# A change to a kernel

A Trainium2 kernel in Tile for eight cores. Each change is traced through the code before it is run; then its result is given, and at the end why.

## The inputs

From the reference program:

~~~python
D_MODEL = 1024
BATCH = 1
SEQ = 256
DEPTH = 1
DEC_BATCH = 1
DEC_SEQ = 512
PAST_LEN = 128
PLE_DIM = 256
N_ATTN_HEADS = 8
ATTN_HEAD_DIM = 64
ATTN_WIDTH = N_ATTN_HEADS * ATTN_HEAD_DIM
DILATED_PATTERNS = ((128, 1), (512, 4), (2048, 16))
REL_BUCKETS = 32
REL_MAX_DISTANCE = 1024
SSD_HEADS = 8
SSD_HEAD_DIM = 64
SSD_INNER = SSD_HEADS * SSD_HEAD_DIM
SSD_GROUPS = 2
SSD_STATE = 128
SSD_CONV = 5
SSD_CHUNK = 128
CONV_DIM = SSD_INNER + 2 * SSD_GROUPS * SSD_STATE
MIX_WIDTH = ATTN_WIDTH + SSD_INNER
IN_PROJ = 3 * ATTN_WIDTH + SSD_INNER + CONV_DIM + 2 * SSD_HEADS
PROJ_SPLITS = (ATTN_WIDTH, 2 * ATTN_WIDTH, 3 * ATTN_WIDTH, 3 * ATTN_WIDTH + SSD_INNER, 3 * ATTN_WIDTH + SSD_INNER + CONV_DIM)
N_EXPERTS = 16
EXPERT_FF = 2816
CAPACITY_FACTOR = 2
EPS = 1e-6
kernel_name = 'hybrid_dilated_ssd_expert_choice_encoder'
_drawn_inputs = setup_float32
def setup_float32(seed: int = 0) -> dict:
    key = jax.random.key(0)
    ks = jax.random.split(key, 24)
    f32 = jnp.float32
    nrm = lambda k, shape, scale: jax.random.normal(k, shape, f32) * scale
    gain = lambda k, shape: 1.0 + 0.05 * jax.random.normal(k, shape, f32)
    dt0 = jnp.exp(jax.random.uniform(ks[10], (DEPTH, 2, SSD_HEADS), f32, math.log(1e-3), math.log(1e-1)))
    return {
        'x_prompt': nrm(ks[0], (BATCH, SEQ, D_MODEL), 1.0),
        'x_sample': nrm(ks[1], (DEC_BATCH, DEC_SEQ, D_MODEL), 1.0),
        'p_prompt': nrm(ks[2], (DEPTH, BATCH, SEQ, PLE_DIM), 1.0),
        'p_sample': nrm(ks[3], (DEPTH, DEC_BATCH, DEC_SEQ, PLE_DIM), 1.0),
        'rel_bias': nrm(ks[4], (REL_BUCKETS, N_ATTN_HEADS), 0.2),
        'g_mix': gain(ks[5], (DEPTH, D_MODEL)),
        'w_in': nrm(ks[6], (DEPTH, D_MODEL, IN_PROJ), D_MODEL ** -0.5),
        'conv_w': nrm(ks[7], (DEPTH, SSD_CONV, CONV_DIM), SSD_CONV ** -0.5),
        'conv_b': nrm(ks[8], (DEPTH, CONV_DIM), 0.02),
        'dt_bias': dt0 + jnp.log(-jnp.expm1(-dt0)),
        'a_log': jnp.log(jax.random.uniform(ks[9], (DEPTH, 2, SSD_HEADS), f32, 1.0, 16.0)),
        'd_skip': gain(ks[11], (DEPTH, SSD_HEADS)),
        'g_ssd': gain(ks[12], (DEPTH, SSD_INNER)),
        'w_out': nrm(ks[13], (DEPTH, MIX_WIDTH, D_MODEL), MIX_WIDTH ** -0.5),
        'g_ffn': gain(ks[14], (DEPTH, D_MODEL)),
        'w_router': nrm(ks[15], (DEPTH, D_MODEL, N_EXPERTS), D_MODEL ** -0.5),
        'w_gate': nrm(ks[16], (DEPTH, N_EXPERTS, D_MODEL, EXPERT_FF), D_MODEL ** -0.5),
        'w_up': nrm(ks[17], (DEPTH, N_EXPERTS, D_MODEL, EXPERT_FF), D_MODEL ** -0.5),
        'w_down': nrm(ks[18], (DEPTH, N_EXPERTS, EXPERT_FF, D_MODEL), EXPERT_FF ** -0.5),
        'g_pg': gain(ks[19], (DEPTH, D_MODEL)),
        'w_pg': nrm(ks[20], (DEPTH, D_MODEL, D_MODEL), D_MODEL ** -0.5),
        'w_ple': nrm(ks[21], (DEPTH, PLE_DIM, D_MODEL), PLE_DIM ** -0.5),
        'g_ple': gain(ks[22], (DEPTH, D_MODEL)),
        'g_final': gain(ks[23], (D_MODEL,)),
    }
def setup_float32(seed=0):
    import zlib
    import numpy as np
    out = dict(_drawn_inputs(seed))
    spreads = {}
    factors = {'rel_bias': 3.078, 'd_skip': 2.88, 'g_pg': 7.25, 'g_ple': 2.845, 'conv_b': 3.048}
    for name, (base, spread) in spreads.items():
        noise = np.random.default_rng([zlib.crc32(name.encode()), seed]).standard_normal(out[name].shape)
        drawn = base * np.exp(spread * noise) if base else spread * noise
        out[name] = __import__('jax').numpy.asarray(drawn.astype(out[name].dtype))
    for name, factor in factors.items():
        out[name] = (out[name] * factor).astype(out[name].dtype)
    return out
def setup_inputs():
    return {k: jnp.asarray(v).astype(jnp.bfloat16) for k, v in setup_float32(0).items()}
~~~

## The kernel

This version passes the check below. Parts that the changes do not touch are left out, as marked.

~~~python
import math
from contextlib import ExitStack
import ml_dtypes
import numpy as np
import concourse.bass as bass
from concourse import mybir
from concourse.replica_groups import PhysicalAddress, get_dma_mask_from_physical, logical_to_physical_core_id
BF = mybir.dt.bfloat16
F32 = mybir.dt.float32
ALU = mybir.AluOpType
ACT = mybir.ActivationFunctionType
AX = mybir.AxisListType
ALL = ("core_a", "core_b", "hbm")
GROUPS = [list(range(8))]
EPS = 1e-6
NEG = -30000.0
BASE = 16384
SLOT = 4096
def input_shard_spec():
    return {
        "p_prompt": (None, None, ALL, None),
        "p_sample": (None, None, ALL, None),
        "rel_bias": (None, ALL),
        "dt_bias": (None, None, ALL),
        "a_log": (None, None, ALL),
        "d_skip": (None, ALL),
        "w_gate": (None, ALL, None, None),
        "w_up": (None, ALL, None, None),
        "w_down": (None, ALL, None, None),
    }
def _bucket(rel):
    n = np.abs(rel)
    large = 8 + (np.log(np.maximum(n, 1) / 8) / math.log(1024 / 8) * 8).astype(np.int32)
    large = np.minimum(large, 15)
    return (np.where(rel > 0, 16, 0) + np.where(n < 8, n, large)).astype(np.int32)
def _consts():
    p = np.arange(128)
    ident = np.eye(128)
    tie = np.where(p[None, :] < p[:, None], -2e-38, 0.0)
    blk = np.tile(np.arange(4)[None], (128, 1))
    tri_incl = (p[:, None] <= p[None, :]).astype(np.float64)
    iota = np.tile(np.arange(96)[None], (128, 1))
    cbf = np.concatenate([ident, ident[::-1], tri_incl, iota, blk, tie], 1)
    d = np.arange(1024) - 511
    cnt = (np.abs(d) <= 64).astype(int)
    cnt = cnt + ((d % 4 == 0) & (np.abs(d) <= 256)) + ((d % 16 == 0) & (np.abs(d) <= 1024))
    oh = np.zeros((33, 1024))
    oh[_bucket(d), np.arange(1024)] = 1.0
    oh[:, cnt == 0] = 0
    oh[32] = np.where(cnt > 0, np.log(np.maximum(cnt, 1)), NEG)
    return cbf.astype(ml_dtypes.bfloat16), oh.astype(ml_dtypes.bfloat16)
def kernel(tc, ins, outs):
    nc = tc.nc
    PE, V, S, G, SP = nc.tensor, nc.vector, nc.scalar, nc.gpsimd, nc.sync
    cbf_np, oh_np = _consts()
    cbf_d = nc.inline_tensor(cbf_np, name="cbf_d")
    oh_d = nc.inline_tensor(oh_np, name="oh_d")
    hank_d = nc.dram_tensor("hank_d", [1, 1024], BF)
    pid = SP.partition_id()
    vid = V.partition_id()
    grp = pid // 4
    w_in = ins["w_in"][0]
    wg_d, wu_d, wd_d = ins["w_gate"][0], ins["w_up"][0], ins["w_down"][0]
    with tc.sbuf_pool(name="arena", bufs=1) as ar, tc.psum_pool(name="ps", bufs=1) as pp, ExitStack() as regions:
        def after(i, j):
            tc.add_manual_dep(i.ins, j.ins.name, NOSYNC, reason="order")
        def region(*engines):
            regions.close()
            regions.enter_context(tc.manual_schedule(engines={mybir.EngineType.SP, mybir.EngineType.Pool, *engines}))
        ACTE, PEE, DVEE = mybir.EngineType.Activation, mybir.EngineType.PE, mybir.EngineType.DVE
        region()
        count = [0]
        def at(off, shape, dt, name):
            count[0] += 1
            assert off % 32 == 0
            return ar.tile(shape, dt, name=name, tag=f"{name}_{count[0]}", offset=off)
        class Region:
            def __init__(self, off, size):
                self.off, self.end = off, off + size
            def __call__(self, shape, dt, name):
                n = int(np.prod(shape[1:])) * (2 if dt == BF else 4)
                n = -(-n // 32) * 32
                o = self.off
                self.off += n
                assert self.off <= self.end, (name, self.off - self.end)
                return at(o, shape, dt, name)
        NOSYNC = mybir.DependencyInfo(mybir.DependencyClass.NoSync, mybir.DependencyReason.DATA)
        def slot(i):
            return BASE + i * SLOT
        def ps(tag, dt=F32):
            shape = [128, 8, 128] if dt == BF else [128, 512]
            return pp.tile(shape, dt, name=tag, tag=tag, bufs=1 if tag in ("ac", "tp") else 2)
        K = Region(0, BASE)
        cbf = K([128, 1380], BF, "cbf")
        cf = K([128, 512], F32, "cf")
        ones_ = K([128, 128], BF, "ones")
        ones = ones_[:]
        ident, jx, tri_ib = (cbf[:, i * 128:(i + 1) * 128] for i in range(3))
        iota, blkc, tie = cbf[:, 384:480], cbf[:, 480:484], cbf[:, 484:996]
        mf, mb = cbf[:, 996:1124], cbf[:, 1124:1252]
        identf, tri_i, tri_s, onesf = (cf[:, i * 128:(i + 1) * 128] for i in range(4))
        nones_ = K([128, 1], BF, "nones")
        nones = nones_[:]
        epsc = K([128, 1], F32, "epsc")[:, 0:1]
        x1 = K([96, 1024], F32, "x1")
        affo = K([96, 16], F32, "affo")
        xeT = K([128, 2, 8, 96], BF, "xeT")
        x1Tg = K([128, 8, 96], F32, "x1Tg")
        gcol = K([128, 4, 8], BF, "gcol")
        gff = K([128, 8], F32, "gff")
        gpf = K([128, 8], F32, "gpf")
        scf = K([64, 1], F32, "scf")
        rst = K([128, 8], F32, "rst")
        half = K([128, 1], F32, "half")
        rkr = K([96, 8, 2], F32, "rkr")
        last = []
        def wload(tile_ap, src):
            i = SP.dma_start(out=tile_ap, in_=src)
            if len(last) >= 4:
                tc.add_manual_dep(
                    i.ins, last[-4].ins.name,
                    mybir.DependencyInfo(mybir.DependencyClass.Sync, mybir.DependencyReason.DATA),
                    reason="short dma queue")
            last.append(i)
            return i
# ... lines 126 to 137 left out
        def issue(n):
            while n and order:
                key = order.pop(0)
                k, e, c = key
                if k == "p":
                    load_ple()
                    continue
                if k == "s":
                    load_small(c)
                    continue
                if k == "q":
                    load_wpg()
                    continue
                i = len(loaded)
                n -= 1
                o = first[i] if i < len(first) else cyc[(i - len(first)) % len(cyc)]
                if k == "d" and e == 1 and c >= 6:
                    t = [at(o, [128, 4, 256], BF, "wd"), at(o + 2048, [128, 4, 256], BF, "wd")]
                    f0, c0 = (c % 3) * 8, 512 + (c - 6) // 3 * 256
                    for f1 in (0, 4):
                        n1 = 4 if f1 == 0 or c % 3 < 2 else 2
                        f = f0 + f1
                        wload(t[f1 // 4][:, 0:n1, :],
                              wd_d[e, f * 128:(f + n1) * 128, c0:c0 + 256].rearrange("(k p) d -> p k d", p=128))
                elif k == "d":
                    t = at(o, [128, 4, 512], BF, "wd")
                    dh, f0 = c // 6, (c % 6) * 4
                    for j in range(2 if c % 6 < 5 else 1):
                        f = f0 + 2 * j
                        wload(t[:, 2 * j:2 * j + 2, :],
                              wd_d[e, f * 128:(f + 2) * 128, dh * 512:dh * 512 + 512].rearrange("(k p) d -> p k d", p=128))
                else:
                    src = wg_d if k == "g" else wu_d
                    t = at(o, [128, 8, 256], BF, "w" + k)
                    for h in range(2):
                        wload(t[:, h * 4:h * 4 + 4, :],
                              src[e, h * 512:(h + 1) * 512, c * 256:(c + 1) * 256].rearrange("(k p) f -> p k f", p=128))
                loaded[key] = t
# ... lines 176 to 178 left out
        RW = Region(slot(37), 3 * SLOT)
        wi = RW([128, 8, 578], BF, "wi")
        xn = RW([96, 1024], BF, "xn")
        wo = at(slot(43), [128, 8, 1024], BF, "wo")
        ohs = R0([33, 1024], BF, "ohs")
        hrow = R0([1, 1024], BF, "hrow")
        xTo = R0([128, 8, 96], BF, "xTo")
        rb = R0([33, 1], BF, "rb")
        grow = R0([32, 128], BF, "grow")
        cw = R0([6, 320], BF, "cw")
        hcol = R0([64, 8], BF, "hcol")
        hcf = R0([64, 8], F32, "hcf")
        scal = R0([128, 6], BF, "scal")
        wrb = R0([128, 8, 16], BF, "wrb")
        wdt = R0([128, 8, 16], BF, "wdt")
        wr = R0([128, 8, 16], F32, "wr")
        S.dma_start(out=wdt[:], in_=w_in[:, 3072:3088].rearrange("(k p) c -> p k c", p=128), allow_slow_non_contiguous=True)
        S.dma_start(out=wrb[:], in_=ins["w_router"][0].rearrange("(k p) e -> p k e", p=128))
        SP.dma_start(out=xown[0:32, :], in_=ins["x_prompt"][0][bass.ds(pid * 32, 32), :])
        SP.dma_start(out=xown[32:96, :], in_=ins["x_sample"][0][bass.ds(pid * 64, 64), :])
        G.dma_start(out=cbf[:, 0:612], in_=cbf_d[:, :])
        V.memset(cbf[:, 612:996], 0.0)
        V.memset(ones, 1.0)
        V.memset(nones, -1.0)
        V.memset(onesf, 1.0)
        V.tensor_copy(identf, ident)
        consts = [
            V.tensor_copy(tri_i, tri_ib),
            V.tensor_tensor(tri_s, tri_i, identf, ALU.subtract),
            V.tensor_scalar(mf, tri_i, 2e30, -1e30, ALU.mult, ALU.add),
            V.tensor_scalar(mb, tri_s, 2e30, -1e30, ALU.mult, ALU.add),
        ]
        V.memset(epsc, EPS)
        for i, n in enumerate(("g_mix", "g_pg", "g_ffn")):
            G.dma_start(out=grow[i * 8:i * 8 + 8, :], in_=ins[n][0].rearrange("(k p) -> k p", p=128))
        G.dma_start(out=grow[24:32, 0:64], in_=ins["g_ssd"][0].rearrange("(k p) -> k p", p=64))
        G.dma_start(out=ohs[:], in_=oh_d[:, :])
        V.memset(rb[:], 1.0)
        V.memset(half[:], -0.5)
        G.dma_start(out=rb[0:32, :], in_=ins["rel_bias"][:, :])
        def wiload(c0, src_off, n):
            i = SP.dma_start(out=wi[:, :, c0:c0 + n], in_=w_in[:, bass.ds(src_off, n)].rearrange("(k p) c -> p k c", p=128),
                             allow_slow_non_contiguous=True)
            last.append(i)
        wiload(512, pid * 64 + 1024, 64)
        wiload(384, pid * 64, 64)
        wiload(448, pid * 64 + 512, 64)
        wiload(256, pid * 64 + 2048, 64)
        wiload(320, pid * 64 + 1536, 64)
        SP.dma_start(out=scal[:, 0:2], in_=ins["dt_bias"][0].rearrange("d o -> o d").to_broadcast([128, 2]), allow_slow_non_contiguous=True)
        SP.dma_start(out=scal[:, 2:4], in_=ins["a_log"][0].rearrange("d o -> o d").to_broadcast([128, 2]), allow_slow_non_contiguous=True)
        SP.dma_start(out=scal[:, 4:5], in_=ins["d_skip"][:, :].to_broadcast([128, 1]), allow_slow_non_contiguous=True)
        for src, p0, p1 in ((ins["conv_w"][0], 0, 5), (ins["conv_b"], 5, 6)):
            SP.dma_start(out=cw[p0:p1, 0:256].rearrange("k (s c) -> k s c", s=2),
                         in_=src[:, 512:1024].rearrange("k (s c) -> k s c", s=2)[:, :, bass.ds(grp * 128, 128)])
            SP.dma_start(out=cw[p0:p1, 256:320], in_=src[:, bass.ds(pid * 64, 64)])
        wiload(0, grp * 128 + 2560, 128)
        wiload(128, grp * 128 + 2816, 128)
        issue(8)
        for (p0, r0) in ((64, 0), (0, 512)):
            for h in range(2):
                wload(wo[p0:p0 + 64, h * 4:h * 4 + 4, :],
                      ins["w_out"][0][r0 + h * 256:r0 + h * 256 + 256, :].rearrange("(r p) d -> p r d", p=64))
        issue(17)
        S.preload_act_table_set("natural_log_exp_and_others")
        junk = R0([128, 1024], BF, "junk")
        hoff = R0.off
        hank = R0([128, 896], BF, "hank")
        with tc.collective(replica_groups=GROUPS, shared_outs=[xT[:]], sems=1, stream="x") as cc:
            pt = ps("tp", BF)
            PE.transpose(pt[:, 0, 0:24], grow[0:24, :], ident[0:24, 0:24])
            V.tensor_copy(gcol[:, 0:3, :].rearrange("p i k -> p (i k)"), pt[:, 0, 0:24])
            S.activation(junk[0:96, 0:560], xown[:, 0:560], ACT.Square, accum_out=rst[0:96, 0:1])
            V.scalar_tensor_tensor(junk[0:96, 560:1024], xown[:, 560:1024], 1.0, xown[:, 560:1024], ALU.mult, ALU.mult,
                                   accum_out=rst[0:96, 2:3])
            V.tensor_tensor(rst[0:96, 0:1], rst[0:96, 0:1], rst[0:96, 2:3], ALU.add)
            S.activation(rst[0:96, 1:2], rst[0:96, 0:1], ACT.Ln, bias=epsc[0:96], scale=1.0 / 1024)
            S.activation(rst[0:96, 1:2], rst[0:96, 1:2], ACT.Exp, scale=-0.5)
            V.tensor_scalar(xn[:], xown[:], rst[0:96, 1:2], None, ALU.mult)
            for h in range(2):
                pt = ps(("tp", "ac")[h], BF)
                s = slice(h * 4, h * 4 + 4)
                for k in range(4):
                    c = (h * 4 + k) * 128
                    last_t = PE.transpose(pt[:, k, 0:96], xn[:, c:c + 128], ident[0:96, 0:96])
                last_x = V.tensor_tensor(xTo[:, s, :], pt[:, 0:4, 0:96], gcol[:, 0, s].unsqueeze(2).to_broadcast([128, 4, 96]), ALU.mult)
            for i in consts:
                after(i, last_x)
            for h in range(2):
                p_ = ps("pj")
                after(PE.matmul(p_[0:1, :], rb[:], ohs[:, h * 512:(h + 1) * 512], start=True, stop=True), last_t)
                S.copy(hrow[:, h * 512:(h + 1) * 512], p_[0:1, :])
            inc = cc.remote_dma_broadcast_einops(xT[:].rearrange("p r k f -> p r (k f)"), xTo[:].rearrange("p k f -> p (k f)"),
                                                 remote_sem=cc.sems[0], repeat="R p f -> S p R f")
            G.dma_start(out=hank_d[:, :], in_=hrow[:])
            hap = hank_d[:, :]
            G.dma_start(out=hank[:], in_=bass.AP(tensor=hap.tensor, offset=hap.offset, ap=[[1, 128], [1, 896]]))
            xoff = R0.off
            xbp = R0([128, 3, 776], BF, "xbp")
            for c0, c1 in ((0, 2), (258, 262), (774, 776)):
                V.memset(xbp[:, :, c0:c1], 0.0)
            cc.wait_inc(cc.sems[0], inc, acquire=[xT[:]])
        for d in range(2):
            after(V.tensor_copy(wi[:, :, 576 + d:577 + d], wdt[:, :, bass.ds(vid + d * 8, 1)]), last_x)
        ptw = ps("tp", BF)
        PE.transpose(ptw[:, 3, 0:32], grow[:], ident[0:32, 0:32])
        V.tensor_copy(hcol[:], ptw[0:64, 3, 24:32])
        cwT = R0([128, 3, 6], F32, "cwT")
        for m, (c0, n) in enumerate(((0, 128), (128, 128), (256, 64))):
            PE.transpose(ptw[0:n, m, 0:6], cw[:, c0:c0 + n], ident[0:6, 0:6])
        V.tensor_copy(cwT[:, 0:2, :], ptw[:, 0:2, 0:6])
        V.tensor_copy(cwT[0:64, 2, :], ptw[0:64, 2, 0:6])
        dg = R0([128, 3, 5, 128], BF, "dg")
        for m in range(3):
            n = 128 if m < 2 else 64
            for k in range(5):
                V.tensor_scalar(dg[0:n, m, k, 0:n], ident[0:n, 0:n], cwT[0:n, m, k:k + 1], None, ALU.mult)
        A = R0([128, 2], F32, "A")
        S.activation(A[:], scal[:, 2:4], ACT.Exp)
        seqs = ((0, 256, 0), (256, 512, 260))
        zoff = R0.off
# ... lines 300 to 309 left out
        def xcols(si, k):
            return xT[:, :, k, 0:32] if si == 0 else xT[:, :, k, 32:96]
        def proj(c0, si):
            n = seqs[si][1]
            p_ = ps("pj")
            for k in range(8):
                PE.matmul(p_[:, 0:n], wi[:, k, c0:c0 + 128], xcols(si, k), start=k == 0, stop=k == 7)
            return p_
        voff = R0.off
        vdf = R0([66, 768], F32, "vdf")
        for si in (1, 0):
            q0, n, b0 = seqs[si]
            p_ = ps("pj")
            for k in range(8):
                PE.matmul(p_[0:66, 0:n], wi[:, k, 512:578], xcols(si, k), start=k == 0, stop=k == 7)
            (S.copy if si else V.tensor_copy)(vdf[:, q0:q0 + n], p_[0:66, 0:n])
        pv = ps("ac")
        for t in range(6):
            PE.transpose(pv[:, t * 66:t * 66 + 66], vdf[:, t * 128:(t + 1) * 128], identf[0:66, 0:66])
# ... lines 329 to 337 left out
        for d in range(2):
            V.tensor_scalar(dtc[:, d, :], dtc[:, d, :], scal[:, d:d + 1], None, ALU.add)
        dtf = dtc[:].rearrange("p d t -> p (d t)")
        V.scalar_tensor_tensor(d2[:], dtf, -1.0, dtf, ALU.mult, ALU.min)
        S.activation(d2[:], d2[:], ACT.Exp)
        S.activation(d2[:], d2[:], ACT.Ln, bias=onesf[:, 0:1])
        V.scalar_tensor_tensor(dtf, dtf, 0.0, d2[:], ALU.max, ALU.add)
        V.tensor_scalar(d2[:], dtf, 1e-35, None, ALU.max)
        S.activation(lnd[:].rearrange("p d t -> p (d t)"), d2[:], ACT.Ln)
        for d in range(2):
# ... lines 348 to 350 left out
        V.tensor_copy(pre[:, :, 3:4], av[:, :, 2:3])
        V.tensor_tensor(pre[:, :, 4:5], av[:, :, 2:3], av[:, :, 3:4], ALU.add)
        V.tensor_tensor(pre[:, :, 5:6], pre[:, :, 4:5], av[:, :, 4:5], ALU.add)
        for si in (1, 0):
            q0, n, b0 = seqs[si]
            p_ = proj(384, si)
            V.tensor_scalar(qT[:, q0:q0 + n], p_[0:64, 0:n], 0.125, None, ALU.mult)
            S.copy(kT[:, q0:q0 + n], p_[64:128, 0:n])
        pc = ps("ac")
        for d in range(2):
            PE.matmul(pc[:, d * 6:d * 6 + 6], (tri_i, tri_s)[d], av[:, d, :], start=True, stop=False)
            PE.matmul(pc[:, d * 6:d * 6 + 6], onesf, pre[:, d, :], start=False, stop=True)
        V.tensor_copy(cum[:].rearrange("p d t -> p (d t)"), pc[:, 0:12])
        V.tensor_tensor(bia[:, 0, :], lnd[:, 0, :], cum[:, 0, :], ALU.subtract)
        V.tensor_tensor(bia[:, 1, :], lnd[:, 1, :], cum[:, 1, :], ALU.add)
        RS = R0.off
        W = R0([128, 6, 512], BF, "W")
        Df = R0([128, 2, 6, 128], F32, "Df")
        Wd = at(voff, [128, 2, 6, 128], BF, "Wd")
        E_ = [at(slot(25) + 2048 + i * 1024, [128, 512], BF, "E") for i in range(2)]
        ET_ = [at(slot(25) + 4096 + i * 1024, [128, 4, 128], BF, "ET") for i in range(2)]
        nm = R0([128, 6, 2], F32, "nm")
        def attn_a(T):
# ... lines 374 to 381 left out
            E = E_[T % 2]
# ... lines 383 to 386 left out
        def attn_b(T):
# ... lines 388 to 392 left out
                po[si] = ps("ac")
            E, ET = E_[T % 2], ET_[T % 2]
# ... lines 395 to 403 left out
        def rows(si):
# ... lines 405 to 408 left out
                pr = ps("rw")
# ... lines 410 to 412 left out
            for t in range(nt):
                T = t0 + t
# ... lines 415 to 418 left out
            for t in range(nt):
                T = t0 + t
# ... lines 421 to 424 left out
        def proj_conv(m, si):
            q0, n, b0 = seqs[si]
            p_ = proj(m * 128, si)
            dst = xbp[:, m, b0 + 2:b0 + 2 + n]
            if m == 0:
                V.tensor_copy(dst, p_[:, 0:n])
            elif m == 1:
                S.copy(dst, p_[:, 0:n])
            else:
                V.tensor_copy(dst[0:64], p_[0:64, 0:n])
                S.copy(zr[:, q0:q0 + n], p_[64:128, 0:n])
# ... lines 436 to 457 left out
        for t in range(6):
            b = (t if t < 2 else t - 2) * 128
            V.tensor_tensor(W[:, t, b:b + 128], Wd[:, 0, t, :], Wd[:, 1, t, :], ALU.add)
        issue(3)
        def warm(n, behind):
            p_ = ps("rw")
            for i in range(n):
                j = PE.matmul(p_[:], ident, cbf[:, 0:512], start=True, stop=True)
                after(j, behind)
        RC = Region(slot(40), 3 * SLOT)
        BT = RC([128, 768], BF, "BT")
        CT = RC([128, 768], BF, "CT")
# ... lines 470 to 484 left out
        V.tensor_copy(gff[:], gcol[:, 2, :])
        V.tensor_scalar(gpf[:], gcol[:, 1, :], 16.0, None, ALU.mult)
        V.tensor_copy(scf[:], scal[0:64, 4:5])
        V.tensor_scalar(dsk[:], ident[0:64, 0:64], scf[:], None, ALU.mult)
        V.tensor_tensor(wr[:], wrb[:], gcol[:, 2, :].unsqueeze(2).to_broadcast([128, 8, 16]), ALU.mult)
        with tc.collective(replica_groups=GROUPS, shared_outs=[mixa[:]], sems=2, stream="mix") as cc:
            inc1 = cc.remote_dma_broadcast_einops(mixa[64:128], mixs[64:128], remote_sem=cc.sems[1], rearrange="R p S f -> S p R f")
            for si in (1, 0):
# ... lines 493 to 495 left out
                def cb(t):
                    pcb[t] = ps("at")
                    PE.matmul(pcb[t][:, 0:n], BT[:, (t0 + t) * 128:(t0 + t + 1) * 128], CT[:, q0:q0 + n], start=True, stop=True)
                cb(0)
                cb(1)
                px = ps("tp", BF)
                for t in range(nt):
                    PE.transpose(px[:, t, 0:64], xsT[:, (t0 + t) * 128:(t0 + t + 1) * 128], ident[0:64, 0:64])
                silus.append(S.copy(xtok[:, t0:t0 + nt, :], px[:, 0:nt, 0:64]))
                py = ps("ac")
                for t in range(nt):
                    T = t0 + t
                    Gt = Gt_[t % 2]
                    V.tensor_tensor(Gt[:, 0:n], pcb[t][:, 0:n], W[:, T, 0:n], ALU.mult)
                    PE.matmul(py[0:64, 0:n], xtok[:, T, :], Gt[:, 0:n], start=t == 0, stop=False)
                    if t + 2 < nt:
                        cb(t + 2)
                ssd = PE.matmul(py[0:64, 0:n], dsk[:], xsT[:, q0:q0 + n], start=False, stop=True)
                o = mixs[0:64, :, 0:32] if si == 0 else mixs[0:64, :, 32:96]
                mixed = V.tensor_tensor(o, py[0:64, 0:n].rearrange("p (c f) -> p c f", c=8),
                                zs[:, q0:q0 + n].rearrange("p (c f) -> p c f", c=8), ALU.mult)
            for r in range(8):
                if r < 6:
                    i = V.tensor_scalar(wo[0:64, r, :], wo[0:64, r, :], hcf[:, r:r + 1], None, ALU.mult)
                    tc.add_manual_dep(i.ins, mixed.ins.name, NOSYNC, reason="later")
                else:
                    i = S.activation(wo[0:64, r, :], wo[0:64, r, :], ACT.Copy, scale=hcf[:, r:r + 1])
                    tc.add_manual_dep(i.ins, silus[-1].ins.name, NOSYNC, reason="later")
            inc0 = cc.remote_dma_broadcast_einops(mixa[0:64], mixs[0:64], remote_sem=cc.sems[0], rearrange="R p S f -> S p R f")
            cc.wait_inc(cc.sems[1], inc1, acquire=[mixa[64:128]])
            cc.wait_inc(cc.sems[0], inc0, acquire=[mixa[0:64]])
        issue(3)
        region(ACTE)
        RM = Region(RS, slot(37) - RS)
        hna = RM([128, 6, 1024], BF, "hna")
        affr = RM([128, 6, 2], F32, "affr")
        hn = RM([96, 1024], BF, "hn")
        sq = at(zoff, [64, 8, 96], BF, "sq")
# ... lines 534 to 537 left out
        RG = Region(slot(25) + 2048, RS - slot(25) - 2048)
# ... lines 539 to 542 left out
        LT = Region(toff, RS - toff)
        hT = [LT([128, 22, 96], BF, "hT")]
        sg_ = [LT([128, 192], BF, "sg") for _ in range(3)]
        last_gu = {}
        def gate_up(e, c):
            wgt, wut = loaded["g", e, c], loaded["u", e, c]
            p_ = ps("pj")
            for u, w in ((0, wgt), (1, wut)):
                for f in range(2):
                    for k in range(8):
                        oo = (u * 2 + f) * 96
                        last_gu[e] = PE.matmul(p_[:, oo:oo + 96], w[:, k, f * 128:(f + 1) * 128], xeT[:, e, k, :],
                                               start=k == 0, stop=k == 7)
            sg = sg_[c % 3]
            S.activation(sg[:], p_[:, 0:192], ACT.Silu)
            V.tensor_tensor(hT[e][:, 2 * c:2 * c + 2, :].rearrange("p f t -> p (f t)"), sg[:], p_[:, 192:384], ALU.mult)
            issue(2)
        with tc.collective(replica_groups=GROUPS, shared_outs=[hna[:], affr[:], rkr[:]], sems=3, stream="route") as cc:
            pre = S.preload_act_table_set("natural_log_exp_and_others")
            for one in silus:
                tc.add_manual_dep(pre.ins, one.ins.name, NOSYNC, reason="table order")
# ... lines 564 to 566 left out
            for g in range(2):
                for r in range(4):
                    pgm = PE.matmul(pg[0:64, g * 96:g * 96 + 96], ones[0:64, 0:64], sq[:, g * 4 + r, :], start=r == 0, stop=r == 3)
            S.activation(rbg[:], pg[0:64, 0:192], ACT.Ln, bias=epsc[0:64], scale=1.0 / 256)
            S.activation(rbg[:], rbg[:], ACT.Exp, scale=-0.5)
            for g in range(2):
                s = slice(g * 4, g * 4 + 4)
                V.tensor_tensor(mixa[0:64, s, :], mixa[0:64, s, :],
                                rbg[:, g * 96:g * 96 + 96].unsqueeze(1).to_broadcast([64, 4, 96]), ALU.mult)
            warm(8, pgm)
            px1 = [ps("pj"), ps("pj")]
            def x1t(h):
                pt = ps("at")
                for k in range(4):
                    c = (h * 4 + k) * 128
                    PE.transpose(pt[:, k * 96:k * 96 + 96], x1[:, c:c + 128], identf[0:96, 0:96])
                (V.tensor_copy if h else S.copy)(x1T[:, h * 4:h * 4 + 4, :].rearrange("p k t -> p (k t)"), pt[:, 0:384])
            for h in range(2):
                for r in range(8):
                    PE.matmul(px1[h][0:96, :], mixa[:, r, :], wo[:, r, h * 512:(h + 1) * 512], start=r == 0, stop=r == 7)
                V.tensor_tensor(x1[:, h * 512:(h + 1) * 512], px1[h][0:96, :], xown[:, h * 512:(h + 1) * 512], ALU.add)
                S.activation(junk[0:96, 0:512], x1[:, h * 512:(h + 1) * 512], ACT.Square, accum_out=rst[0:96, 2 + h:3 + h])
                x1t(h)
            V.tensor_tensor(rst[0:96, 4:5], rst[0:96, 2:3], rst[0:96, 3:4], ALU.add)
            S.activation(rst[0:96, 5:6], rst[0:96, 4:5], ACT.Ln, bias=epsc[0:96], scale=1.0 / 1024)
            S.activation(rst[0:96, 5:6], rst[0:96, 5:6], ACT.Exp, scale=-0.5)
            issue(6)
            rs1 = rst[0:96, 5:6]
            hnv = V.tensor_scalar(hn[:, 0:512], x1[:, 0:512], rs1, None, ALU.mult)
            S.activation(hn[:, 512:1024], x1[:, 512:1024], ACT.Copy, scale=rs1)
            pl = ps("ac")
# ... lines 598 to 632 left out
                pcs = ps("ac")
# ... lines 634 to 663 left out
            for c in range(2):
                gate_up(0, c)
            dispatch(1)
            for (b0, nb, cap, off) in ((0, 2, 32, 0.0), (2, 4, 64, 32.0)):
                for e in range(2):
                    sl = slice(b0, b0 + nb)
                    V.tensor_scalar(rks[:, sl, e], rnk[:, e, sl], float(cap), 1000.0, ALU.is_ge, ALU.mult)
                    V.scalar_tensor_tensor(rks[:, sl, e], rnk[:, e, sl], off, rks[:, sl, e], ALU.add, ALU.add)
            i2 = cc.remote_dma_broadcast_einops(rkr[:], rks[:], remote_sem=cc.sems[2], rearrange="R (S a) b e -> S (b a) R e",
                                                sizes=dict(a=16, b=6))
            cc.wait_inc(cc.sems[2], i2, acquire=[rkr[:]])
        region()
        def load_small(i):
            out, src = ((pin[0:32, :], ins["p_prompt"][0, 0]), (pin[32:96, :], ins["p_sample"][0, 0]),
                        (g2[:, 0, :], ins["g_ple"][:, :]), (g2[:, 1, :], ins["g_final"][:].unsqueeze(0)))[i]
            SP.dma_start(out=out, in_=src)
        def load_ple():
            for h in range(2):
                wload(wple[:, h, :], ins["w_ple"][0][h * 128:h * 128 + 128, :])
        def load_wpg():
            wload(wpg[:, 0, :], ins["w_pg"][0][0:128, :])
        L = Region(slot(25), 12 * SLOT)
        hT.append(L([128, 22, 96], BF, "hT"))
# ... lines 687 to 712 left out
        fin = at(slot(43), [96, 8, 1024], BF, "fin")
        yT = [L([128, 4, 96], BF, "yT") for _ in range(2)]
        def ws_a(e, dh, p_):
            for c in range(6):
                w = loaded["d", e, dh * 6 + c]
                for j in range(4 if c < 5 else 2):
                    f = c * 4 + j
                    for m in range(4):
                        i = PE.matmul(p_[:, m * 96:m * 96 + 96], w[:, j, m * 128:m * 128 + 128], hT[e][:, f, :],
                                      start=f == 0 and m == 0, stop=f == 21 and m == 3, skip_group_check=True)
                        if f == 0 and m == 0:
                            after(i, last_gu[e])
                issue(1)
        def ws_q(c, p_):
            w = loaded["d", 1, 6 + c]
            for j in range(8 if c < 2 else 6):
                f = c * 8 + j
                for m in range(2):
                    PE.matmul(p_[:, m * 96:m * 96 + 96], w[j // 4][:, j % 4, m * 128:m * 128 + 128], hT[1][:, f, :],
                              start=f == 0 and m == 0, stop=f == 21 and m == 1, skip_group_check=True)
        def ws_b(e, c0, n, p_, y, tp=None):
            pt = tp or ps("tp", BF)
            for m in range(n):
                PE.transpose(pt[0:96, m, :], y[:, m, :], ident)
            V.tensor_copy(ye[e][:, c0:c0 + n * 128], pt[0:96, 0:n, :].rearrange("p m t -> p (m t)"))
        def evac(p_, n, y):
            S.copy(y[:, 0:n, :].rearrange("p m t -> p (m t)"), p_[:, 0:n * 96])
        def down_ws(e, dh):
            p_ = ps("rw")
            ws_a(e, dh, p_)
            evac(p_, 4, yT[dh])
            ws_b(e, dh * 512, 4, p_, yT[dh])
        copies = []
        def down_q(p_, c):
            w = loaded["d", 1, 9 + c]
            for j in range(8 if c < 2 else 6):
                f = c * 8 + j
                PE.matmul(p_[0:96, 256:512], hT[1][:, f, :], w[j // 4][:, j % 4, :], start=f == 0, stop=f == 21)
            if c == 2:
                copies.append(S.copy(ye[1][:, 768:1024], p_[0:96, 256:512]))
        def selection(e):
            for r in range(8):
                V.tensor_scalar(swt[:, :, r, :], iota[0:96, :].rearrange("p (b a) -> p b a", b=6), rkr[:, r, e:e + 1],
                                affo[:, 2 * r + e:2 * r + e + 1], ALU.is_equal, ALU.mult)
            pt = ps("tp", BF)
            for b in range(6):
                PE.transpose(pt[:, b, 0:96], swt[:, b].rearrange("p r a -> p (r a)"), ident[0:96, 0:96])
            V.tensor_copy(sel[:, e], pt[:, 0:6, 0:96])
        def rs_from(dst, a, b):
            if b is not None:
                V.tensor_tensor(dst, a, b, ALU.add)
            G.tensor_tensor(dst, dst, half[0:96], ALU.pow)
        def add_eps(a):
            V.tensor_scalar(a, a, 1024 * EPS, None, ALU.add)
        def ple():
            pt = ps("tp", BF)
            for k in range(2):
                PE.transpose(pt[:, k, 0:96], pin[:, k * 128:(k + 1) * 128], ident[0:96, 0:96])
            V.tensor_copy(pinT[:], pt[:, 0:2, 0:96])
            for h in range(2):
# ... lines 773 to 777 left out
            for i, gb in enumerate((gpb, gnb)):
                for h in range(2):
                    p_ = ps("at")
                    PE.matmul(p_[0:96, :], ones[0:1, 0:96], g2[:, i, h * 512:h * 512 + 512], start=True, stop=True)
                    S.activation(gb[:, h * 512:h * 512 + 512], p_[0:96, :], ACT.Copy, scale=(16.0, 32.0)[i])
            add_eps(st[:, 0:1])
            rs_from(st[:, 2:3], st[:, 0:1], st[:, 1:2])
            V.scalar_tensor_tensor(ehb[:], eh[:], st[:, 2:3], gpb[:], ALU.mult, ALU.mult)
        for c in range(2, 11):
            gate_up(0, c)
            if c == 4:
                selection(0)
            if c == 7:
                selection(1)
        with tc.collective(replica_groups=GROUPS, shared_outs=[yea[0][:], *(y[:] for y in yea1)], sems=4, stream="ye") as cc:
            pat = dict(sizes=dict(a=16, b=6), repeat="R (b a) f -> S (R a) b f")
            down_ws(0, 0)
            down_ws(0, 1)
            j0 = cc.remote_dma_broadcast_einops(yea[0][:], ye[0][:], remote_sem=cc.sems[0], **pat)
            cc.wait_inc(cc.sems[0], j0, acquire=[yea[0][:]])
            for c in range(11):
                gate_up(1, c)
                if c == 4:
                    for r in range(8):
                        V.memset(fin[:, r, :], 0.0)
                if c == 8:
                    ple()
            region(ACTE, DVEE, PEE)
            cmt = [ps("at"), ps("at")]
            pgt = [ps("pj"), ps("pj")]
            def com(e, k0, k1):
                for k in range(k0, k1):
                    if e == 0:
                        y, c = yea[0], k * 128
                    elif k < 4:
                        y, c = yea1[0], k * 128
                    else:
                        y, c = yea1[1 + (k - 4) // 2], k % 2 * 128
                    for b in range(6):
                        PE.matmul(cmt[k // 4][:, k % 4 * 96:k % 4 * 96 + 96], y[:, b, c:c + 128], sel[:, e, b, :],
                                  start=e == 0 and k % 4 == 0 and b == 0, stop=e == 1 and k % 4 == 3 and b == 5,
                                  skip_group_check=True)
            def x2_cols(k0, k1):
                n = k1 - k0
                s, c = slice(k0, k1), slice(k0 % 4 * 96, (k0 % 4 + n) * 96)
                V.tensor_tensor(x2c[:, s, :], cmt[k0 // 4][:, c].rearrange("p (k t) -> p k t", k=n), x1Tg[:, s, :], ALU.add)
                V.tensor_tensor(x2T[:, s, :], x2c[:, s, :], gpf[:, s].unsqueeze(2).to_broadcast([128, n, 96]), ALU.mult)
                S.activation(sqc[:, s, :], x2c[:, s, :], ACT.Square)
            def stat(k0, k1):
                for k in range(k0, k1):
                    PE.matmul(pst[0:96, 0:1], sqc[:, k, :], ones[:, 0:1], start=k == 0, stop=k == 7)
            def tokens(k0, k1):
                h = k0 // 4
                if k0 % 4 == 0:
                    PE.matmul(pcm[h][0:96, :], ident[0:96, 0:96], ehb[:, h * 512:h * 512 + 512], start=True, stop=False,
                              skip_group_check=True)
                for k in range(k0, k1):
                    PE.matmul(pcm[h][0:96, k % 4 * 128:k % 4 * 128 + 128], x2c[:, k, :], identf, is_transpose=True,
                              start=False, stop=False, skip_group_check=True)
            def gate(k, h2):
                PE.matmul(pgt[h2][0:96, :], x2T[:, k, :], wpg[:, k, h2 * 512:h2 * 512 + 512], start=k == 0, stop=k == 1)
            def gates(*ks):
                for k in ks:
                    gate(k, 0)
                    gate(k, 1)
            p1, pq = ps("rw"), ps("rw")
            ws_a(1, 0, p1)
            evac(p1, 4, yT[0])
            ws_q(0, pq)
            ws_b(1, 0, 4, p1, yT[0])
            j1 = cc.remote_dma_broadcast_einops(yea1[0][:], ye[1][:, 0:512], remote_sem=cc.sems[1], **pat)
            cc.wait_inc(cc.sems[1], j1, acquire=[yea1[0][:]])
# ... lines 850 to 852 left out
            ws_q(2, pq)
            evac(pq, 2, yT[1])
            pst = p1
            for k in range(2, 6):
                wload(wpg[:, k, :], ins["w_pg"][0][k * 128:(k + 1) * 128, :])
            tq = ps("tp", BF)
            pcm = [ps("ac")]
            com(1, 0, 4)
            x2_cols(0, 4)
            down_q(pq, 0)
            ws_b(1, 512, 2, pq, yT[1], tq)
            pcm.append(ps("tp"))
            jq0 = cc.remote_dma_broadcast_einops(yea1[1][:], ye[1][:, 512:768], remote_sem=cc.sems[2], **pat)
# ... lines 866 to 872 left out
            for k in (6, 7, 1):
                i = SP.dma_start(out=wpg[:, k, :], in_=ins["w_pg"][0][k * 128:(k + 1) * 128, :])
                tc.add_manual_dep(
                    i.ins, copies[-1].ins.name,
# ... lines 877 to 918 left out
        SP.dma_start(out=outs[0][0, 0:32, :], in_=ob[0:32])
        SP.dma_start(out=outs[1][0, 0:64, :], in_=ob[32:96])
# ... lines 921 to 924 left out
~~~

## The check

Each version is built for the chip and then run in the instruction-level simulator with its race detector on. The run must end, and the outputs must be finite and agree with the reference within bounds. A version can fail by a data race, a semaphore race, a deadlock, NaN or inf, wrong values, a read of memory that it has not written, or a refusal by the build. The simulator fills memory that was never written with NaN and refuses most reads of bytes that still belong to an earlier tile. Tile gives a tile its slot at its first write; tiles of one tag take their slots in the order in which the code first writes them, while other ready work may be reordered; a deadlock over slots is found when the kernel is built.

## Change 1, to the kernel above

~~~diff
--- before.py
+++ after.py
@@ -36,11 +36,8 @@
 def _consts():
     p = np.arange(128)
     ident = np.eye(128)
-    tie = np.where(p[None, :] < p[:, None], -2e-38, 0.0)
-    blk = np.tile(np.arange(4)[None], (128, 1))
     tri_incl = (p[:, None] <= p[None, :]).astype(np.float64)
-    iota = np.tile(np.arange(96)[None], (128, 1))
-    cbf = np.concatenate([ident, ident[::-1], tri_incl, iota, blk, tie], 1)
+    cbf = np.concatenate([ident, ident[::-1], tri_incl], 1)
     d = np.arange(1024) - 511
     cnt = (np.abs(d) <= 64).astype(int)
     cnt = cnt + ((d % 4 == 0) & (np.abs(d) <= 256)) + ((d % 16 == 0) & (np.abs(d) <= 1024))
@@ -96,7 +93,7 @@
         ones_ = K([128, 128], BF, "ones")
         ones = ones_[:]
         ident, jx, tri_ib = (cbf[:, i * 128:(i + 1) * 128] for i in range(3))
-        iota, blkc, tie = cbf[:, 384:480], cbf[:, 480:484], cbf[:, 484:996]
+        iota, blkc, tie = cbf[:, 384:480], cbf[:, 384:388], cbf[:, 484:996]
         mf, mb = cbf[:, 996:1124], cbf[:, 1124:1252]
         identf, tri_i, tri_s, onesf = (cf[:, i * 128:(i + 1) * 128] for i in range(4))
         nones_ = K([128, 1], BF, "nones")
@@ -193,10 +190,13 @@
         wdt = R0([128, 8, 16], BF, "wdt")
         wr = R0([128, 8, 16], F32, "wr")
         S.dma_start(out=wdt[:], in_=w_in[:, 3072:3088].rearrange("(k p) c -> p k c", p=128), allow_slow_non_contiguous=True)
+        S.dma_start(out=scal[:, 0:2], in_=ins["dt_bias"][0].rearrange("d o -> o d").to_broadcast([128, 2]), allow_slow_non_contiguous=True)
+        S.dma_start(out=scal[:, 2:4], in_=ins["a_log"][0].rearrange("d o -> o d").to_broadcast([128, 2]), allow_slow_non_contiguous=True)
+        S.dma_start(out=scal[:, 4:5], in_=ins["d_skip"][:, :].to_broadcast([128, 1]), allow_slow_non_contiguous=True)
         S.dma_start(out=wrb[:], in_=ins["w_router"][0].rearrange("(k p) e -> p k e", p=128))
         SP.dma_start(out=xown[0:32, :], in_=ins["x_prompt"][0][bass.ds(pid * 32, 32), :])
         SP.dma_start(out=xown[32:96, :], in_=ins["x_sample"][0][bass.ds(pid * 64, 64), :])
-        G.dma_start(out=cbf[:, 0:612], in_=cbf_d[:, :])
+        G.dma_start(out=cbf[:, 0:384], in_=cbf_d[:, :])
         V.memset(cbf[:, 612:996], 0.0)
         V.memset(ones, 1.0)
         V.memset(nones, -1.0)
@@ -207,6 +207,7 @@
             V.tensor_tensor(tri_s, tri_i, identf, ALU.subtract),
             V.tensor_scalar(mf, tri_i, 2e30, -1e30, ALU.mult, ALU.add),
             V.tensor_scalar(mb, tri_s, 2e30, -1e30, ALU.mult, ALU.add),
+            V.tensor_scalar(tie[:, 0:128], tri_i, 2e-38, -2e-38, ALU.mult, ALU.add),
         ]
         V.memset(epsc, EPS)
         for i, n in enumerate(("g_mix", "g_pg", "g_ffn")):
@@ -216,8 +217,9 @@
         V.memset(rb[:], 1.0)
         V.memset(half[:], -0.5)
         G.dma_start(out=rb[0:32, :], in_=ins["rel_bias"][:, :])
-        def wiload(c0, src_off, n):
-            i = SP.dma_start(out=wi[:, :, c0:c0 + n], in_=w_in[:, bass.ds(src_off, n)].rearrange("(k p) c -> p k c", p=128),
+        def wiload(c0, src_off, n, k0=0, k1=8):
+            i = SP.dma_start(out=wi[:, k0:k1, c0:c0 + n],
+                             in_=w_in[k0 * 128:k1 * 128, bass.ds(src_off, n)].rearrange("(k p) c -> p k c", p=128),
                              allow_slow_non_contiguous=True)
             last.append(i)
         wiload(512, pid * 64 + 1024, 64)
@@ -225,14 +227,12 @@
         wiload(448, pid * 64 + 512, 64)
         wiload(256, pid * 64 + 2048, 64)
         wiload(320, pid * 64 + 1536, 64)
-        SP.dma_start(out=scal[:, 0:2], in_=ins["dt_bias"][0].rearrange("d o -> o d").to_broadcast([128, 2]), allow_slow_non_contiguous=True)
-        SP.dma_start(out=scal[:, 2:4], in_=ins["a_log"][0].rearrange("d o -> o d").to_broadcast([128, 2]), allow_slow_non_contiguous=True)
-        SP.dma_start(out=scal[:, 4:5], in_=ins["d_skip"][:, :].to_broadcast([128, 1]), allow_slow_non_contiguous=True)
+        wiload(0, grp * 128 + 2560, 128, 0, 4)
         for src, p0, p1 in ((ins["conv_w"][0], 0, 5), (ins["conv_b"], 5, 6)):
             SP.dma_start(out=cw[p0:p1, 0:256].rearrange("k (s c) -> k s c", s=2),
                          in_=src[:, 512:1024].rearrange("k (s c) -> k s c", s=2)[:, :, bass.ds(grp * 128, 128)])
             SP.dma_start(out=cw[p0:p1, 256:320], in_=src[:, bass.ds(pid * 64, 64)])
-        wiload(0, grp * 128 + 2560, 128)
+        wiload(0, grp * 128 + 2560, 128, 4, 8)
         wiload(128, grp * 128 + 2816, 128)
         issue(8)
         for (p0, r0) in ((64, 0), (0, 512)):
@@ -280,6 +280,9 @@
             cc.wait_inc(cc.sems[0], inc, acquire=[xT[:]])
         for d in range(2):
             after(V.tensor_copy(wi[:, :, 576 + d:577 + d], wdt[:, :, bass.ds(vid + d * 8, 1)]), last_x)
+        p_ = ps("ac")
+        PE.matmul(p_[:, 0:96], ones, tri_ib[:, 0:96], start=True, stop=True)
+        after(V.tensor_scalar(iota, p_[:, 0:96], -1.0, None, ALU.add), last_x)
         ptw = ps("tp", BF)
         PE.transpose(ptw[:, 3, 0:32], grow[:], ident[0:32, 0:32])
         V.tensor_copy(hcol[:], ptw[0:64, 3, 24:32])
@@ -515,7 +518,7 @@
                 mixed = V.tensor_tensor(o, py[0:64, 0:n].rearrange("p (c f) -> p c f", c=8),
                                 zs[:, q0:q0 + n].rearrange("p (c f) -> p c f", c=8), ALU.mult)
             for r in range(8):
-                if r < 6:
+                if r < 5:
                     i = V.tensor_scalar(wo[0:64, r, :], wo[0:64, r, :], hcf[:, r:r + 1], None, ALU.mult)
                     tc.add_manual_dep(i.ins, mixed.ins.name, NOSYNC, reason="later")
                 else:
@@ -737,11 +740,6 @@
             V.tensor_copy(ye[e][:, c0:c0 + n * 128], pt[0:96, 0:n, :].rearrange("p m t -> p (m t)"))
         def evac(p_, n, y):
             S.copy(y[:, 0:n, :].rearrange("p m t -> p (m t)"), p_[:, 0:n * 96])
-        def down_ws(e, dh):
-            p_ = ps("rw")
-            ws_a(e, dh, p_)
-            evac(p_, 4, yT[dh])
-            ws_b(e, dh * 512, 4, p_, yT[dh])
         copies = []
         def down_q(p_, c):
             w = loaded["d", 1, 9 + c]
@@ -791,11 +789,17 @@
                 selection(1)
         with tc.collective(replica_groups=GROUPS, shared_outs=[yea[0][:], *(y[:] for y in yea1)], sems=4, stream="ye") as cc:
             pat = dict(sizes=dict(a=16, b=6), repeat="R (b a) f -> S (R a) b f")
-            down_ws(0, 0)
-            down_ws(0, 1)
+            p0, p1 = ps("rw"), ps("rw")
+            ws_a(0, 0, p0)
+            evac(p0, 4, yT[0])
+            ws_a(0, 1, p1)
+            ws_b(0, 0, 4, p0, yT[0])
+            evac(p1, 4, yT[1])
+            gate_up(1, 0)
+            ws_b(0, 512, 4, p1, yT[1])
             j0 = cc.remote_dma_broadcast_einops(yea[0][:], ye[0][:], remote_sem=cc.sems[0], **pat)
             cc.wait_inc(cc.sems[0], j0, acquire=[yea[0][:]])
-            for c in range(11):
+            for c in range(1, 11):
                 gate_up(1, c)
                 if c == 4:
                     for r in range(8):
~~~

### Trace

1. Hunks in order.
   - `_consts` drops `iota`, `blk` and `tie`; `cbf_d` becomes [128,384].
   - `blkc` moves from `cbf[:, 480:484]` to `cbf[:, 384:388]`.
   - The three `scal` DMAs move from SP to S.
   - The constant DMA fills `cbf[:, 0:384]` instead of `0:612`.
   - A fifth `consts` entry writes `tie[:, 0:128]`, columns 484:612.
   - `wiload` gains `k0, k1`; the `wi[:, :, 0:128]` load is split into k 0:4 and 4:8.
   - A matmul into a `ps("ac")` tile, then a V op, writes `iota`, columns 384:480.
   - Row r=5 of the `wo` scaling moves from V to S.
   - `down_ws` is unrolled over two `rw` tiles, with `gate_up(1, 0)` before the `ye` send; the later loop starts at 1.

2. Values of `tie`. Old: -2e-38 where column < row, else 0. New: `tri_i * 2e-38 - 2e-38`. `tri_i` is 1 where p <= j, giving 0; otherwise it is 0, giving -2e-38. Column j < row p is the second case, so the two agree. 2e-38 exceeds the smallest normal number, 1.18e-38, so no subnormal is involved. Columns 612:996 keep `V.memset(cbf[:, 612:996], 0.0)`. The values are equal.

3. Values of `iota`. `PE.matmul(p_[:, 0:96], ones, tri_ib[:, 0:96], ...)` sums (p <= j) over 128 rows: j=0 gives 1, j=47 gives 48, j=95 gives 96. The -1.0 makes 0, 47, 95, all exact in bf16. `ones` is 128 by 128, so all 128 partitions get the row. `tri_ib` is columns 256:384, still inside the DMA's range. The operands are bf16 in SBUF, the output is fp32 in PSUM, and V reads PSUM into SBUF; all legal. `blkc` as columns 384:388 reads 0,1,2,3, what `np.arange(4)` held.

4. Can the extra `ac` tile close a cycle? `ac` has one buffer. Its earlier tile is the h=1 transpose, whose last reader is `last_x`. The new matmul can start once that is done, and its V reader is ordered `after(..., last_x)`, in the same direction. The next `ac` tile in the printed order is `pv`, written later and released by the `iota` op. There is no backward edge.

5. Do the new writes cover all of `cbf` that is read? Written now: 0:384 by DMA, 384:480 by the `iota` op, 484:612 by `tie`, 612:996 by memset, 996:1252 by `mf` and `mb`. Before, the DMA covered 0:612 without a hole. Columns 480:484 now have no printed writer: `blkc` has left them, `iota` ends at 480 and `tie` begins at 484. Does anything still read them? `warm` does: `j = PE.matmul(p_[:], ident, cbf[:, 0:512], start=True, stop=True)`. Its moving operand is columns 0 to 511, so 480, 481, 482 and 483 are read on all 128 partitions.

6. Is `warm` really executed, and could those bytes hold something? `warm(8, pgm)` stands in the route collective with no condition, so eight matmuls read the hole. `cbf` is the first tile of `K = Region(0, BASE)`, at byte 0, and those columns are bytes 960 to 967 of each partition. The region's later tiles sit at higher offsets. The names cut from `cbf` in print (`ident`, `jx`, `tri_ib`, `iota`, `tie`, `mf`, `mb`) all miss 480:484, and the new `blkc` is inside `iota`. Never-written bytes hold NaN. Each output in columns 480:484 sums 128 products with `ident`, including 0 times NaN, so all 128 partitions of those four PSUM columns become NaN.

7. Does the value reach an output? `p_` in `warm` is a `ps("rw")` tile that `warm` itself never reads. A later `rw` user opens with `start=True`, which the Trainium skill's PSUM page says clears the bits of the whole bank, so later matmuls overwrite. The outputs need not carry the NaN. The read of unwritten bytes and the NaN products still happen, and the check names such a read as a failure in itself.

8. The `scal` DMAs on S. The `scal` tile is created before them, and its readers (`A`, `dtc`, `scf`) come later and are ordered through the tile. The source expressions are unchanged, and an ACT-issued DMA is a plain HWDGE copy. Columns 0:2, 2:4 and 4:5 are all still written.

9. `wiload` split. The first call covers k 0:4 from rows 0:512, the second k 4:8 from rows 512:1024, both at `grp * 128 + 2560`. Together they fill `wi[:, 0:8, 0:128]`. The default 0:8 leaves other calls alone. One more entry in `last` shifts only which DMA `last[-4]` names, always an earlier one on SP.

10. Row r=5 on S. `hcf[:, 5:6]` is a [64,1] F32 scale, as rows 6 and 7 use. Its edge is to `silus[-1]`, already issued on ACT. `mixa` consumers read `wo` through its tile, so the edge to the later matmul stays.

11. Unrolled down projection. `p0, p1 = ps("rw"), ps("rw")` fill both `rw` buffers; p0 is first written in `ws_a(0, 0, p0)`, p1 in `ws_a(0, 1, p1)`. `evac` on each reads it and frees it; `ws_b` takes `y` and a `tp` tile and does not touch p_. The order of `issue` calls is 6 times `issue(1)`, 6 more, then `issue(2)` from `gate_up(1, 0)`, the same sequence as before, so loads and slot readers keep their order. `gate_up(1, 0)` writes `hT[1][:, 0:2]`, and the loop from c=1 to 10 writes the remaining 20 rows: 22 in all. The `issue(2)` of that call merely precedes the `ye` wait now. `yT[0]` and `yT[1]` are each written once before their `ws_b`. This part holds.

12. Weighing. The values of `iota`, `tie` and `blkc`, the DMA moves and the reordered projection all close. The one fault is certain on every schedule: eight `warm` matmuls read columns 480:484 of `cbf`, which nothing printed writes. It is met in the route phase, before any later stage. It might be reported as NaN in PSUM instead, and a pass stays possible only if a discarded product is tolerated. The forecast is a failure by a read of never-written memory.

Verdict before the run: it reads memory that it has not written, or goes out of bounds (chance of passing: 14 in 100).

### Result

The version read memory that it had not written, or went out of bounds.

~~~text
concourse.bass_interp.WorkerFailure: Worker process crashed during simulation: 1 (exit code 1), 2 (exit code 1), 3 (exit code 1), 4 (exit code 1), 5 (exit code 1), 6 (exit code 1), 7 (exit code 1), 8 (exit code 1)
Worker 1 raised RuntimeError: Attempt to read data for sbuf tensor cbf_106 (id: 6) accessed memory that's partially uninitialized
(The other workers' errors are in this exception's `raised`, and on stderr.)
~~~

## Trying a fix

Step 5 found this fault and step 6 its reader: `cbf_106` in the message is the `cbf` tile, and "partially uninitialized" fits the gap 480:484 between `iota` and `tie` within the `cbf[:, 0:512]` that `warm` reads. The repair gives those four columns finite values.

~~~diff
--- before.py
+++ after.py
@@ -198,4 +198,5 @@
         SP.dma_start(out=xown[32:96, :], in_=ins["x_sample"][0][bass.ds(pid * 64, 64), :])
         G.dma_start(out=cbf[:, 0:384], in_=cbf_d[:, :])
+        V.memset(cbf[:, 480:484], 0.0)
         V.memset(cbf[:, 612:996], 0.0)
         V.memset(ones, 1.0)
~~~

All of columns 0:1252 now has a writer, and 480:484 overlaps no other write, so `warm` reads only finite data and its product is discarded. The memset takes no new space. What the first fault may have hidden is the rest of the change, chiefly the reordered projection; the trace's steps 8 to 11 favour it. Chance of passing: 88 in 100.

The patched version passed the check.

The run confirms that columns 480:484 were the only bytes the check refused, and the rest of the change passes with them, though no hunk was tested alone and nothing ran on a chip. The memset cures the fault, since `warm` now multiplies defined zeros, and gives up no part of the change. Narrowing the operand `cbf[:, 0:512]` and its output in `warm` would also serve, for the reader shown in print.

## Why change 1 failed

The rule comes from the check: a plain matmul's read of never-written bytes is refused, even where its product is thrown away. Before the change the load of `cbf[:, 0:612]` covered the four columns, carrying `blk` there.

On a chip (not run) the stray bytes would reach only four columns of a `ps("rw")` tile that `warm` never reads, and the printed later `rw` users open with `start=True`.

The trace in hindsight. Step 5 decided it by listing every column range written and by naming the reader, which the try credits to step 6. Step 6 holds in finding an unconditional call of that reader. The NaN products that steps 6 and 7 expect did not form in this run, since the simulator refused the read itself. That settles the doubt left open in step 12.

The patched version's pass, with a single memset added, agrees with steps 2, 3, 4 and 8 to 11 in the simulator only. That the route-phase `warm` is the first reader stays likely, since earlier calls could stand in left-out lines.

To carry over. When a constant load is shortened and its pieces are rebuilt by other writers, list the column ranges now written against every read of the tile, including reads that span several pieces and reads whose result is thrown away.
